# A change to a kernel

A Trainium2 kernel in Tile for eight cores. Each change is traced through the code before it is run; then its result is given, and at the end why.

## The inputs

From the reference program:

~~~python
D_MODEL = 1024
BATCH = 1
SEQ = 512
DEPTH = 1
D_RNN = D_MODEL
RNN_BLOCKS = 16
RNN_BLOCK_W = D_RNN // RNN_BLOCKS
CONV_W = 4
LRU_C = 8.0
HEAD_DIM = 64
N_Q_HEADS = D_MODEL // HEAD_DIM
N_KV_HEADS = 4
GQA_GROUP = N_Q_HEADS // N_KV_HEADS
WINDOW = 128
ATTN_BLOCK = WINDOW
ROPE_THETA = 10000.0
Q_W = N_Q_HEADS * HEAD_DIM
KV_W = N_KV_HEADS * HEAD_DIM
D_FF = 4 * D_MODEL
PLE_DIM = 256
NORM_EPS = 1e-6
IN_WIDTHS = [D_RNN, D_RNN, Q_W, KV_W, KV_W, D_MODEL, D_MODEL]
IN_TOTAL = int(sum(IN_WIDTHS))
SPLIT_IDX = [int(v) for v in np.cumsum(IN_WIDTHS)[:-1]]
kernel_name = 'hybrid_rglru_swa_sink_gated_block'
_drawn_inputs = setup_float32
def setup_float32(seed: int = 0) -> dict:
    key = jax.random.key(0)
    ks = jax.random.split(key, 24)
    f32 = jnp.float32
    L = DEPTH
    def nrm(k, shape, scale):
        return jax.random.normal(k, shape, f32) * scale
    u = jax.random.uniform(ks[10], (L, D_RNN), f32, minval=0.9, maxval=0.999)
    s_a = u ** (1.0 / LRU_C)
    lru_lambda = jnp.log(s_a) - jnp.log1p(-s_a)
    return {
        'x': nrm(ks[0], (BATCH, SEQ, D_MODEL), 1.0),
        'p': nrm(ks[1], (DEPTH, BATCH, SEQ, PLE_DIM), 1.0),
        'g_mix': 1.0 + nrm(ks[2], (L, D_MODEL), 0.02),
        'w_in': nrm(ks[3], (L, D_MODEL, IN_TOTAL), D_MODEL ** -0.5),
        'conv_w': nrm(ks[4], (L, CONV_W, D_RNN), CONV_W ** -0.5),
        'conv_b': nrm(ks[5], (L, D_RNN), 0.01),
        'w_rg': nrm(ks[6], (L, RNN_BLOCKS, RNN_BLOCK_W, RNN_BLOCK_W), RNN_BLOCK_W ** -0.5),
        'b_rg': nrm(ks[7], (L, D_RNN), 0.01),
        'w_ig': nrm(ks[8], (L, RNN_BLOCKS, RNN_BLOCK_W, RNN_BLOCK_W), RNN_BLOCK_W ** -0.5),
        'b_ig': nrm(ks[9], (L, D_RNN), 0.01),
        'lru_lambda': lru_lambda,
        'w_rnn_proj': nrm(ks[11], (L, D_RNN, D_MODEL), D_RNN ** -0.5),
        'q_gain': 1.0 + nrm(ks[12], (L, HEAD_DIM), 0.02),
        'k_gain': 1.0 + nrm(ks[13], (L, HEAD_DIM), 0.02),
        'sinks': nrm(ks[14], (L, N_Q_HEADS), 0.5),
        'w_attn_proj': nrm(ks[15], (L, Q_W, D_MODEL), Q_W ** -0.5),
        'w_out': nrm(ks[16], (L, D_MODEL, D_MODEL), D_MODEL ** -0.5),
        'g_mlp': 1.0 + nrm(ks[17], (L, D_MODEL), 0.02),
        'w_up': nrm(ks[18], (L, D_MODEL, D_FF), D_MODEL ** -0.5),
        'w_down': nrm(ks[19], (L, D_FF, D_MODEL), D_FF ** -0.5),
        'g_ple': 1.0 + nrm(ks[20], (L, D_MODEL), 0.02),
        'w_ple_gate': nrm(ks[21], (L, D_MODEL, D_MODEL), D_MODEL ** -0.5),
        'w_ple_proj': nrm(ks[22], (L, PLE_DIM, D_MODEL), PLE_DIM ** -0.5),
    }
def setup_float32(seed=0):
    import zlib
    import numpy as np
    out = dict(_drawn_inputs(seed))
    spreads = {}
    factors = {'g_mix': 7.687,
     'conv_b': 9.256,
     'b_rg': 57.987,
     'b_ig': 51.896,
     'q_gain': 8.0,
     'k_gain': 8.0,
     'sinks': 64.0,
     'g_mlp': 17.072,
     'g_ple': 200.0,
     'w_ple_gate': 29.144,
     'p': 8.0,
     'w_ple_proj': 8.0}
    for name, (base, spread) in spreads.items():
        noise = np.random.default_rng([zlib.crc32(name.encode()), seed]).standard_normal(out[name].shape)
        drawn = base * np.exp(spread * noise) if base else spread * noise
        out[name] = __import__('jax').numpy.asarray(drawn.astype(out[name].dtype))
    for name, factor in factors.items():
        out[name] = (out[name] * factor).astype(out[name].dtype)
    return out
def setup_inputs():
    return {k: jnp.asarray(v).astype(jnp.bfloat16) for k, v in setup_float32(0).items()}
~~~

## The kernel

This version passes the check below.

~~~python
import numpy as np
import concourse.bass as bass
import concourse.tile as tile
from concourse import mybir
from concourse.masks import make_identity
AF = mybir.ActivationFunctionType
ALU = mybir.AluOpType
AX = mybir.AxisListType
BF = mybir.dt.bfloat16
F32 = mybir.dt.float32
ALL = ("core_a", "core_b", "hbm")
GROUPS = [list(range(8))]
EPS = 1e-6
NEG = -1e30
def input_shard_spec():
    return {
        "x": (None, ALL, None),
        "conv_w": (None, None, ALL),
        "conv_b": (None, ALL),
        "w_rg": (None, ALL, None, None),
        "b_rg": (None, ALL),
        "w_ig": (None, ALL, None, None),
        "b_ig": (None, ALL),
        "lru_lambda": (None, ALL),
        "w_rnn_proj": (None, None, ALL),
        "sinks": (None, ALL),
        "w_attn_proj": (None, None, ALL),
        "w_out": (None, None, ALL),
        "g_mlp": (None, ALL),
        "w_up": (None, None, ALL),
        "w_down": (None, ALL, None),
        "g_ple": (None, ALL),
        "w_ple_gate": (None, None, ALL),
        "w_ple_proj": (None, None, ALL),
    }
def _tables():
    inv = 10000.0 ** (-np.arange(0, 64, 2, dtype=np.float32) / np.float32(64))
    ang = np.arange(512, dtype=np.float32)[:, None] * inv[None, :].astype(np.float32)
    c, s = np.cos(ang).astype(np.float32), np.sin(ang).astype(np.float32)
    both = np.stack([c.reshape(4, 128, 32), s.reshape(4, 128, 32)], 0)
    return np.ascontiguousarray(both.transpose(2, 0, 1, 3).reshape(128, 256))
def kernel(tc, ins, outs):
    nc = tc.nc
    out = outs[0]
    V, S, G, T = nc.vector, nc.scalar, nc.gpsimd, nc.tensor
    ET = mybir.EngineType
    table = nc.inline_tensor(_tables())
    with (
        tc.tile_pool(name="w", bufs=1) as wp,
        tc.tile_pool(name="ex", bufs=1) as xp,
        tc.tile_pool(name="sb", bufs=1) as sp,
        tc.tile_pool(name="tmp", bufs=2) as tp,
        tc.tile_pool(name="ps", bufs=1, space=bass.MemoryType.PSUM) as pp,
    ):
        ring = [0]
        def bank(name, b, shape=(128, 512), dt=F32):
            return pp.tile(list(shape), dt, name=name, tag=f"b{b}", bufs=1)
        def mm(name, shape=(128, 512), dt=F32):
            ring[0] += 1
            return bank(name, ring[0] % 6, shape, dt)
        def tps(name, shape=(128, 1024)):
            return pp.tile(list(shape), BF, name=name, tag="tp", bufs=2)
        def sb(name, shape, dt=F32):
            return sp.tile(list(shape), dt, name=name)
        xh = [xp.tile([128, 4, 8, 64], BF, name=f"xh{c}") for c in range(2)]
        xo = xp.tile([64, 8, 128], BF, name="xo")
        CH = ((0, 128), (128, 256), (256, 512))
        u_all, m_all, h_all = ([xp.tile([128, 8, hi - lo], BF, name=f"{n}_all{c}") for c, (lo, hi) in enumerate(CH)]
                               for n in "umh")
        o_all = [xp.tile([128, 8, 256], BF, name=f"o_all{c}") for c in range(2)]
        s1_all = [xp.tile([128, 8, 2], F32, name=f"s1_all{c}") for c in range(2)]
        d_all = [xp.tile([128, 8, 128], BF, name=f"d_all{t}") for t in range(4)]
        x2_all = [xp.tile([128, 8, 128], BF, name=f"x2_all{t}") for t in range(4)]
        s2_all = [xp.tile([128, 8, 1], F32, name=f"s2_all{t}") for t in range(4)]
        y_all = [xp.tile([128, 8, 128], BF, name=f"y_all{t}") for t in range(4)]
        shared = xh + [xo] + u_all + o_all + m_all + h_all + s1_all + d_all + x2_all + s2_all + y_all
        xs = sb("xs", (128, 512), BF)
        gmb = sb("gmb", (128, 512), BF)
        nc.sync.dma_start(out=xs[:], in_=ins["x"][0].rearrange("t (h c) -> h t c", h=2))
        nc.sync.dma_start(out=gmb[:], in_=ins["g_mix"][0].rearrange("(h c) -> h c", h=2).unsqueeze(1).broadcast_to([2, 64, 512]))
        pid = nc.scalar.partition_id()
        w_in = ins["w_in"][0]
        def cols(dst, start, n, eng):
            eng.dma_start(out=dst, in_=w_in[:, bass.ds(start, n)].rearrange("(k p) f -> p k f", p=128))
        wx, wg, wga, wgb = (wp.tile([128, 8, 128], BF, name=n) for n in ("wx", "wg", "wga", "wgb"))
        wqkv = wp.tile([128, 8, 256], BF, name="wqkv")
        cols(wx[:], pid * 128, 128, nc.scalar)
        cols(wqkv[:, :, 0:128], pid * 128 + 2048, 128, nc.scalar)
        wkv = w_in[:, 3072:3584].rearrange("(k p) (a f) -> p k a f", p=128, a=2)
        gain = sb("gain", (128, 2, 64), BF)
        nc.sync.dma_start(out=gain[:, 0, :], in_=ins["q_gain"][0:1, :].broadcast_to([128, 64]))
        nc.sync.dma_start(out=gain[:, 1, :], in_=ins["k_gain"][0:1, :].broadcast_to([128, 64]))
        tab = sb("tab", (128, 2, 4, 32))
        nc.sync.dma_start(out=tab[:].rearrange("p a t d -> p (a t d)"), in_=table[:, :])
        vec = sb("vec", (10, 128), BF)
        for i, n in enumerate(("g_mlp", "g_ple")):
            nc.sync.dma_start(out=vec[8 + i:9 + i, :], in_=ins[n][0:1, :])
        wgs = sb("wgs", (128, 2, 64), BF)
        sink_b = sb("sink_b", (128, 2), BF)
        xt = sb("xt", (64, 8, 128), BF)
        idb = sb("idb", (128, 128), BF)
        onec = sb("onec", (128, 1))
        pm = sb("pm", (128, 2, 64))
        mhalf = sb("mhalf", (128, 6))
        zero = sb("zero", (128, 128), BF)
        v_sb = sb("v_sb", (128, 4, 65), BF)
        V.memset(zero[:], 0.0)
        epsc = sb("epsc", (128, 1))
        V.memset(epsc[:], EPS)
        V.memset(mhalf[:], -0.5)
        V.memset(onec[:], 1.0)
        oneb = sb("oneb", (128, 1), BF)
        V.memset(oneb[:], 1.0)
        one8 = sb("one8", (128, 8))
        V.memset(one8[:], 1.0)
        V.memset(v_sb[:, :, 64:65], 1.0)
        with tc.collective(
            replica_groups=GROUPS, sems=len(shared), shared_outs=[a[:] for a in shared]
        ) as cc, tc.manual_schedule(engines={ET.PE, ET.Activation, ET.DVE, ET.Pool, ET.SP}):
            sem = dict(zip([a.name for a in shared], cc.sems))
            def exchange(dst, src, **pattern):
                inc = cc.remote_dma_broadcast_einops(dst[:], src, remote_sem=sem[dst.name], **pattern)
                cc.wait_inc(sem[dst.name], inc, acquire=[dst[:]])
            def gather(dst, src):
                exchange(dst, src, repeat="R p f -> S p R f")
            def a2a(dst, src):
                exchange(dst, src, rearrange="R p S f -> S p R f")
            make_identity(nc, idb[:])
            for i, n in enumerate(("conv_b", "b_rg", "b_ig", "lru_lambda")):
                G.dma_start(out=vec[i:i + 1, :], in_=ins[n][0:1, :])
            G.dma_start(out=vec[4:8, :], in_=ins["conv_w"][0])
            G.dma_start(out=wgs[:, 0, :], in_=ins["w_rg"][0].rearrange("b i j -> (b i) j"))
            G.dma_start(out=wgs[:, 1, :], in_=ins["w_ig"][0].rearrange("b i j -> (b i) j"))
            G.dma_start(out=sink_b[:], in_=ins["sinks"][0:1, :].broadcast_to([128, 2]))
            dum = sb("dum", (128, 1))
            S.activation(dum[:], onec[:], AF.Sqrt)
            wps = bank("warm", 5)
            def spin(n):
                w = wps
                for i in range(n):
                    T.matmul(w[:, 0:128], zero[:], zero[:], start=True, stop=True)
            ssx = sb("ssx", (128, 1))
            jx = tp.tile([128, 512], BF, name="jx", bufs=1)
            V.tensor_tensor_reduce(out=jx[:], in0=xs[:], in1=xs[:], scale=1.0, scalar=0.0,
                                   op0=ALU.mult, op1=ALU.add, accum_out=ssx[:])
            for h in range(2):
                hs = slice(64 * h, 64 * h + 64)
                V.tensor_copy(pm[hs, :, :], idb[hs, hs].unsqueeze(1).broadcast_to([64, 2, 64]))
            sxp = bank("sxp", 0, (128, 1))
            spin(12)
            T.matmul(sxp[:], pm[:].rearrange("p a b -> p (a b)"), ssx[:], start=True, stop=True)
            rx = sb("rx", (128, 1))
            S.activation(rx[:], sxp[:], AF.Sqrt, scale=1.0 / 1024, bias=epsc[:])
            V.reciprocal(rx[:], rx[:])
            spin(9)
            hx = sb("hx", (128, 512), BF)
            hxT = [sb(f"hxT{c}", (128, 4, 64), BF) for c in range(2)]
            for c in range(2):
                cs = slice(256 * c, 256 * c + 256)
                V.scalar_tensor_tensor(out=hx[:, cs], in0=xs[:, cs], scalar=rx[:], in1=gmb[:, cs],
                                       op0=ALU.mult, op1=ALU.mult)
            for c in range(2):
                hps = tps(f"hps{c}", (128, 256))
                for j in range(2):
                    T.transpose(hps[:, 128 * j:128 * j + 128], hx[:, 256 * c + 128 * j:256 * c + 128 * j + 128], idb[:])
                V.tensor_copy(hxT[c][:].rearrange("p a b -> p (a b)"), hps[:])
                exchange(xh[c], hxT[c][:], repeat="R p c t -> S p c R t")
            G.memset(wqkv[0:1, 0, 128:129], 0.0)
            pid2 = nc.sync.partition_id()
            for a in range(2):
                nc.sync.dma_start(out=wqkv[:, :, 128 + 64 * a:192 + 64 * a],
                                  in_=wkv[:, :, a, bass.ds((pid2 // 2) * 64, 64)])
            cols(wg[:], pid2 * 128 + 1024, 128, nc.sync)
            cols(wga[:], pid2 * 128 + 3584, 128, nc.sync)
            cols(wgb[:], pid2 * 128 + 4608, 128, nc.sync)
            nc.sync.dma_start(out=xt[:].rearrange("p s f -> p (s f)"), in_=ins["x"][0])
            p_sb = sb("p_sb", (128, 4, 256), BF)
            nc.sync.dma_start(out=p_sb[:], in_=ins["p"][0, 0].rearrange("(t p) f -> p t f", p=128))
            def load_w(name, key, n, k=8):
                w = wp.tile([128, k, n], BF, name=name)
                nc.sync.dma_start(out=w[:], in_=ins[key][0].rearrange("(k p) f -> p k f", p=128))
                return w
            wpp = load_w("wpp", "w_ple_proj", 128, 2)
            wrp = load_w("wrp", "w_rnn_proj", 128)
            wap = load_w("wap", "w_attn_proj", 128)
            wo = load_w("wo", "w_out", 128)
            wu = load_w("wu", "w_up", 512)
            wd = wp.tile([128, 4, 1024], BF, name="wd")
            wd_in = ins["w_down"][0].rearrange("(k p) f -> p k f", p=128)
            wpg = wp.tile([128, 8, 128], BF, name="wpg")
            spin(10)
            hT = {}
            for c in range(2):
                for j in range(2):
                    for h in range(2):
                        hT[4 * h + 2 * c + j] = xh[c][:, 2 * j + h].rearrange("p r t -> p (r t)")
            KO = [0, 4, 1, 5, 2, 6, 3, 7]
            vps = tps("vps", (128, 10))
            T.transpose(vps[:], vec[:], idb[0:10, 0:10])
            spin(10)
            cv = sb("cv", (128, 10))
            sp_ = sb("sp_", (128, 1))
            hb = sb("hb", (128, 2))
            c8 = sb("c8", (128, 1))
            gq = sb("gq", (128, 2, 64))
            V.tensor_scalar(out=gq[:, 0, :], in0=gain[:, 0, :], scalar1=0.125, scalar2=None, op0=ALU.mult)
            V.tensor_copy(gq[:, 1, :], gain[:, 1, :])
            gn = sb("gn", (128, 2, 32))
            V.tensor_scalar(out=gn[:], in0=gq[:, :, 32:64], scalar1=-1.0, scalar2=None, op0=ALU.mult)
            rc = sb("rc", (128, 4, 3, 64))
            rs = sb("rs", (128, 4, 3, 64))
            for h, g in ((0, 0), (1, 0), (2, 1)):
                bc = [128, 4, 32]
                V.tensor_mul(rc[:, :, h, 0:32], tab[:, 0], gq[:, g:g + 1, 0:32].broadcast_to(bc))
                V.tensor_mul(rc[:, :, h, 32:64], tab[:, 0], gq[:, g:g + 1, 32:64].broadcast_to(bc))
                V.tensor_mul(rs[:, :, h, 0:32], tab[:, 1], gn[:, g:g + 1, :].broadcast_to(bc))
                V.tensor_mul(rs[:, :, h, 32:64], tab[:, 1], gq[:, g:g + 1, 0:32].broadcast_to(bc))
                if h == 0:
                    V.tensor_copy(cv[:], vps[:])
                    V.tensor_scalar(out=hb[:], in0=cv[:, 1:3], scalar1=0.5, scalar2=None, op0=ALU.mult)
                    S.activation(sp_[:], cv[:, 3:4], AF.Softplus, scale=-1.0)
                    S.activation(dum[:], sp_[:], AF.Tanh)
            V.tensor_scalar(out=c8[:], in0=sp_[:], scalar1=-8.0, scalar2=None, op0=ALU.mult)
            sink = sb("sink", (128, 2, 2))
            nsink = sb("nsink", (128, 2, 2))
            V.tensor_copy(sink[:], sink_b[:].unsqueeze(1).broadcast_to([128, 2, 2]))
            V.tensor_scalar(out=nsink[:], in0=sink[:], scalar1=-1.0, scalar2=None, op0=ALU.mult)
            id2 = sb("id2", (64, 64), BF)
            V.tensor_scalar(out=id2[:], in0=idb[0:64, 0:64], scalar1=2.0, scalar2=None, op0=ALU.mult)
            gh = sb("gh", (128, 1))
            V.tensor_scalar(out=gh[:], in0=cv[:, 8:9], scalar1=0.5, scalar2=None, op0=ALU.mult)
            wrg, wig = sb("wrg", (128, 128), BF), sb("wig", (128, 128), BF)
            for w, i in ((wrg, 0), (wig, 1)):
                G.memset(w[:], 0.0)
                for b in range(2):
                    G.tensor_copy(w[64 * b:64 * b + 64, 64 * b:64 * b + 64], wgs[64 * b:64 * b + 64, i, :])
            mask = sb("mask", (128, 2, 128))
            G.memset(mask[:], 0.0)
            G.affine_select(out=mask[:, 0, :], in_=mask[:, 0, :], compare_op=ALU.is_ge, fill=NEG, base=-1,
                            pattern=[[1, 128]], channel_multiplier=-1)
            G.affine_select(out=mask[:, 1, :], in_=mask[:, 1, :], compare_op=ALU.is_ge, fill=NEG, base=0,
                            pattern=[[-1, 128]], channel_multiplier=1)
            def z_part(ps, w, ks):
                for k in ks:
                    T.matmul(ps[:], w[:, k, :], hT[k], start=(k == KO[0]), stop=(k == KO[-1]))
            qps_ = [bank(f"qkv{i}", 1 + i, (128, 2, 256)) for i in range(2)]
            def qkv_mm(p, i, ks):
                t = 2 * p + i
                for k in ks:
                    T.matmul(qps_[p][:, i, :], hT[k][:, t * 128:(t + 1) * 128], wqkv[:, k, :],
                             start=(i == 0 and k == KO[0]), stop=(i == 1 and k == KO[-1]))
            zx = bank("zx", 0)
            z_part(zx, wx, KO[:4])
            z_part(zx, wx, KO[4:])
            for lo in (0, 128):
                for t in range(2):
                    for k in KO:
                        T.matmul(qps_[0][:, t, lo:lo + 128], hT[k][:, t * 128:(t + 1) * 128], wqkv[:, k, lo:lo + 128],
                                 start=(lo == 0 and t == 0 and k == KO[0]), stop=(lo == 128 and t == 1 and k == KO[-1]))
            qkv_mm(1, 0, KO)
            xc = sb("xc", (128, 512))
            S.activation(xc[:], zx[:], AF.Identity, scale=cv[:, 7:8], bias=cv[:, 0:1])
            xcb = sb("xcb", (128, 512), BF)
            for d in range(1, 4):
                dst = xc if d < 3 else xcb
                V.scalar_tensor_tensor(out=dst[:, d:512], in0=zx[:, 0:512 - d], scalar=cv[:, 7 - d:8 - d],
                                       in1=xc[:, d:512], op0=ALU.mult, op1=ALU.add)
                if d == 2:
                    G.tensor_copy(xcb[:, 0:3], xc[:, 0:3])
            qT = sb("qT", (128, 4, 128), BF)
            kT = sb("kT", (128, 4, 128), BF)
            rq_, ro_ = {}, {}
            def qk_square(p):
                ps = qps_[p]
                sq = tp.tile([128, 6, 64], F32, name="sq")
                S.activation(sq[:].rearrange("p (a b) d -> p a (b d)", a=2), ps[:, :, 0:192], AF.Square)
                return sq
            def v_copy(p):
                S.activation(v_sb[:, 2 * p:2 * p + 2, 0:64], qps_[p][:, :, 192:256], AF.Copy)
            def qk_sum(p, sq):
                ss = tp.tile([128, 6], F32, name="ss")
                V.tensor_reduce(out=ss[:], in_=sq[:], axis=AX.X, op=ALU.add)
                rq = tp.tile([128, 2, 3], F32, name="rq")
                rq_[p] = rq
                ss_[p] = ss
                if p == 0:
                    k_rstd(0)
            ss_ = {}
            def k_rstd(p):
                rq, ss = rq_[p], ss_[p]
                rf = rq[:].rearrange("p a b -> p (a b)")
                G.tensor_scalar(out=rf, in0=ss[:], scalar1=1.0 / 64, scalar2=EPS, op0=ALU.mult, op1=ALU.add)
                G.tensor_tensor(out=rq[:, :, 2], in0=rq[:, :, 2], in1=mhalf[:, 0:2], op=ALU.pow)
            def q_rstd(p):
                rq = rq_[p]
                G.tensor_tensor(out=rq[:, :, 0:2], in0=rq[:, :, 0:2],
                                in1=mhalf[:, 0:4].rearrange("p (a b) -> p a b", a=2), op=ALU.pow)
            def rope_t1(p):
                t1 = tp.tile([128, 2, 3, 64], F32, name="t1")
                t2 = tp.tile([128, 2, 3, 64], F32, name="t2")
                qr = tp.tile([128, 2, 3, 64], BF, name="qr")
                ro_[p] = (t1, t2, qr)
                V.tensor_mul(t1[:], qps_[p][:, :, 0:192].rearrange("p t (h d) -> p t h d", h=3),
                             rc[:, 2 * p:2 * p + 2])
            def rope_t2(p, halves=(0, 1)):
                t1, t2, qr = ro_[p]
                ps = qps_[p][:, :, 0:192].rearrange("p t (h d) -> p t h d", h=3)
                ts_ = slice(2 * p, 2 * p + 2)
                for a in halves:
                    lo, hi = 32 * a, 32 - 32 * a
                    V.tensor_mul(t2[:, :, :, lo:lo + 32], ps[:, :, :, hi:hi + 32], rs[:, ts_, :, lo:lo + 32])
            def q_add(p):
                t1, t2, qr = ro_[p]
                V.tensor_add(qr[:, :, 0:2, :], t1[:, :, 0:2, :], t2[:, :, 0:2, :])
            def k_scale(p):
                t1, t2, qr = ro_[p]
                G.tensor_add(t1[:, :, 2, :], t1[:, :, 2, :], t2[:, :, 2, :])
                G.tensor_mul(qr[:, :, 2, :], t1[:, :, 2, :], rq_[p][:, :, 2:3].broadcast_to([128, 2, 64]))
            def q_T(p):
                t1, t2, qr = ro_[p]
                qps = tps(f"qps{p}", (128, 2, 128))
                for i in range(2):
                    T.transpose(qps[:, i, :], qr[:, i, 0:2, :].rearrange("p h d -> p (h d)"), idb[:])
                kq_[p] = [(qT, qps)]
            def k_T(p):
                t1, t2, qr = ro_[p]
                kps = tps(f"kps{p}", (128, 2, 128))
                for i in range(2):
                    for h in range(2):
                        T.transpose(kps[64 * h:64 * h + 64, i, :], qr[:, i, 2, :], idb[:])
                kq_[p].append((kT, kps))
            kq_ = {}
            def kq_copy(p, which=(0, 1)):
                for w in which:
                    dst, src = kq_[p][w]
                    V.tensor_copy(dst[:, 2 * p:2 * p + 2, :], src[:])
            s_, pb_, es_ = {}, {}, {}
            def scores(c):
                ss_ = []
                for h in range(2):
                    hs = slice(64 * h, 64 * h + 64)
                    sps = bank(f"sps{c}{h}", h + c, (128, 2, 256))
                    for i in range(2):
                        n = 2 * c + i
                        if n == 0:
                            T.matmul(sps[:, 0, 128:256], qT[hs, 0, :], kT[hs, 0, :], start=True, stop=True)
                        else:
                            T.matmul(sps[:, i, :], qT[hs, n, :], kT[hs, n - 1:n + 1, :].rearrange("p a b -> p (a b)"),
                                     start=True, stop=True)
                    ss_.append(sps)
                s_[c] = ss_
            mx_ = {}
            def max_i(c, i):
                if i == 0:
                    mx_[c] = (tp.tile([128, 2, 2], F32, name="mx"), tp.tile([128, 2, 2, 256], F32, name="sv"))
                mx, sv = mx_[c]
                for h in range(2):
                    lo = 128 if 2 * c + i == 0 else 0
                    V.tensor_tensor_reduce(out=sv[:, i, h, lo:256], in0=s_[c][h][:, i, lo:256],
                                           in1=mask[:].rearrange("p a b -> p (a b)")[:, lo:256],
                                           scale=1.0, scalar=NEG, op0=ALU.add, op1=ALU.max,
                                           accum_out=mx[:, i, h:h + 1])
            def max_fin(c, fill=(None, None)):
                mx, sv = mx_[c]
                nm = tp.tile([128, 2, 2], F32, name="nm")
                V.scalar_tensor_tensor(out=nm[:], in0=mx[:], scalar=-1.0, in1=rq_[c][:, :, 0:2],
                                       op0=ALU.mult, op1=ALU.mult)
                if fill[0]:
                    fill[0]()
                V.tensor_tensor(out=nm[:], in0=nm[:], in1=nsink[:], op=ALU.min)
                if fill[1]:
                    fill[1]()
                ea = tp.tile([128, 2, 2], F32, name="ea")
                V.tensor_add(ea[:], nm[:], sink[:])
                s_[c] = (sv, nm, ea)
            def exps(c):
                sv, nm, ea = s_[c]
                pb = tp.tile([128, 2, 2, 256], BF, name="pb")
                for i in range(2):
                    for h in range(2):
                        lo = 128 if 2 * c + i == 0 else 0
                        S.activation(pb[:, i, h, lo:256], sv[:, i, h, lo:256], AF.Exp, bias=nm[:, i, h:h + 1],
                                     scale=rq_[c][:, i, h:h + 1])
                S.activation(ea[:], ea[:], AF.Exp)
                pb_[c] = pb
            o_sb = [sb(f"o_sb{c}", (128, 256), BF) for c in range(2)]
            pT_s = {}
            def p_T(c, parts=(0, 1)):
                pb = pb_[c]
                if 0 in parts:
                    pT_s[c] = tp.tile([128, 2, 2, 2, 128], BF, name="pT")
                pT = pT_s[c]
                for i in parts:
                    lo = 1 if 2 * c + i == 0 else 0
                    pps = tps(f"pps{c}{i}", (128, 2, 2, 128))
                    for h in range(2):
                        for a in range(lo, 2):
                            T.transpose(pps[:, h, a, :], pb[:, i, h, a * 128:(a + 1) * 128], idb[:])
                    V.tensor_copy(pT[:, i, :, lo:2, :], pps[:, :, lo:2, :])
            ops_ = {}
            def pv_mm(c):
                pT = pT_s[c]
                ops = bank("ops0", 0, (128, 2, 2, 65)) if c == 0 else mm("ops1", (128, 2, 2, 65))
                for i in range(2):
                    n = 2 * c + i
                    for h in range(2):
                        for a in range(1 if n == 0 else 0, 2):
                            T.matmul(ops[:, i, h, :], pT[:, i, h, a, :], v_sb[:, n - 1 + a, :],
                                     start=(a == 1 if n == 0 else a == 0), stop=(a == 1))
                ops_[c] = ops
            def pv_out(c):
                ops = ops_[c]
                ea = s_[c][2]
                den = tp.tile([128, 2, 2], F32, name="den")
                V.tensor_add(den[:], ops[:, :, :, 64], ea[:])
                V.reciprocal(den[:], den[:])
                ot = tp.tile([128, 2, 2, 64], BF, name="ot")
                V.tensor_mul(ot[:], ops[:, :, :, 0:64], den[:].unsqueeze(3).broadcast_to([128, 2, 2, 64]))
                ot_[c] = ot
            ot_ = {}
            otp_ = {}
            def o_T_mm(c):
                ot = ot_[c]
                otp = tps(f"otp{c}", (128, 2, 128))
                for i in range(2):
                    T.transpose(otp[:, i, :], ot[:, i].rearrange("p h d -> p (h d)"), idb[:])
                otp_[c] = otp
            def o_T(c):
                V.tensor_copy(o_sb[c][:], otp_[c][:].rearrange("p a b -> p (a b)"))
            eh = sb("eh", (128, 4, 128))
            def embed():
                pT_ = sb("pT_", (128, 2, 512), BF)
                ps = tps("ptp", (128, 2, 512))
                for k in range(2):
                    for t in range(4):
                        T.transpose(ps[:, k, t * 128:(t + 1) * 128], p_sb[:, t, k * 128:(k + 1) * 128], idb[:])
                return pT_, ps
            def embed_b():
                eps_ = bank("eps", 0)
                for t in range(4):
                    for k in range(2):
                        T.matmul(eps_[:, t * 128:(t + 1) * 128], pT_[:, k, t * 128:(t + 1) * 128], wpp[:, k, :],
                                 start=(k == 0), stop=(k == 1))
                S.activation(eh[:].rearrange("p t c -> p (t c)"), eps_[:], AF.Copy, scale=0.5)
            sq0 = qk_square(0)
            v_copy(0)
            gr, gi = bank("gr", 3), bank("gi", 4)
            T.matmul(gr[:], wrg[:], xcb[:], start=True, stop=True)
            T.matmul(gi[:], wig[:], xcb[:], start=True, stop=True)
            qkv_mm(1, 1, KO)
            qk_sum(0, sq0)
            thr, thi = sb("thr", (128, 512)), sb("thi", (128, 512))
            S.activation(thr[:], gr[:], AF.Tanh, bias=hb[:, 0:1], scale=0.5)
            a2 = sb("a2", (128, 512))
            S.activation(a2[:], thr[:], AF.Exp, bias=c8[:], scale=c8[:])
            hm = thr
            av = a2
            bt = thi
            zg = bank("zg", 5)
            rope_t1(0)
            rope_t2(0)
            q_add(0)
            k_scale(0)
            q_T(0)
            kq_copy(0, (0,))
            V.tensor_scalar(out=hm[:], in0=a2[:], scalar1=1.0, scalar2=-1e-30, op0=ALU.subtract, op1=ALU.min)
            z_part(zg, wg, KO[:1])
            k_T(0)
            kq_copy(0, (1,))
            q_rstd(0)
            z_part(zg, wg, KO[1:3])
            scores(0)
            z_part(zg, wg, KO[3:])
            S.activation(av[:], a2[:], AF.Sqrt)
            S.activation(hm[:], hm[:], AF.Sqrt, scale=-0.25)
            rope_t1(1)
            max_i(0, 0)
            max_i(0, 1)
            max_fin(0, (lambda: rope_t2(1, (0,)), lambda: rope_t2(1, (1,))))
            q_add(1)
            exps(0)
            S.activation(thi[:], gi[:], AF.Tanh, bias=hb[:, 1:2], scale=0.5)
            gl = sb("gl", (128, 512))
            S.activation(gl[:], zg[:], AF.Square, scale=float(np.sqrt(0.044715)))
            sq1_ = qk_square(1)
            v_copy(1)
            zga, zgb = bank("zga", 3), bank("zgb", 4)
            z_part(zga, wga, KO[:4])
            q_T(1)
            p_T(0, (0,))
            kq_copy(1, (0,))
            z_part(zga, wga, KO[4:6])
            p_T(0, (1,))
            V.scalar_tensor_tensor(out=bt[:], in0=thi[:], scalar=1.0, in1=xcb[:], op0=ALU.add, op1=ALU.mult)
            G.tensor_mul(bt[:], bt[:], hm[:])
            z_part(zga, wga, KO[6:])
            pv_mm(0)
            z_part(zgb, wgb, KO[:4])
            def gelu_tanh(c):
                cs = slice(256 * c, 256 * c + 256)
                V.scalar_tensor_tensor(out=gl[:, cs], in0=gl[:, cs], scalar=1.0, in1=zg[:, cs], op0=ALU.add, op1=ALU.mult)
                S.activation(gl[:, cs], gl[:, cs], AF.Tanh, scale=float(np.sqrt(2 / np.pi)))
            hr = xc
            u_sb = sb("u_sb", (128, 512), BF)
            def lru_out(c):
                cs = slice(256 * c, 256 * c + 256)
                V.tensor_tensor_scan(hr[:, cs], av[:, cs], bt[:, cs], 0.0 if c == 0 else hr[:, 255:256],
                                     op0=ALU.mult, op1=ALU.add)
            def gelu_out(c):
                cs = slice(256 * c, 256 * c + 256)
                V.scalar_tensor_tensor(out=gl[:, cs], in0=gl[:, cs], scalar=1.0, in1=zg[:, cs], op0=ALU.add, op1=ALU.mult)
            def u_out(c):
                cs = slice(256 * c, 256 * c + 256)
                V.scalar_tensor_tensor(out=u_sb[:, cs], in0=gl[:, cs], scalar=0.5, in1=hr[:, cs], op0=ALU.mult, op1=ALU.mult)
                for k, (lo, hi) in enumerate(CH):
                    if lo // 256 == c:
                        gather(u_all[k], u_sb[:, lo:hi])
            pv_out(0)
            qk_sum(1, sq1_)
            o_T_mm(0)
            o_T(0)
            gather(o_all[0], o_sb[0][:])
            k_rstd(1)
            k_scale(1)
            q_rstd(1)
            gelu_tanh(0)
            gelu_tanh(1)
            sga, sgb = sb("sga", (128, 512)), sb("sgb", (128, 512))
            S.activation(sga[:], zga[:], AF.Tanh, scale=0.5)
            z_part(zgb, wgb, KO[4:6])
            pT_, ptp = embed()
            S.activation(pT_[:], ptp[:], AF.Copy)
            z_part(zgb, wgb, KO[6:])
            k_T(1)
            lru_out(0)
            gelu_out(0)
            lru_out(1)
            u_out(0)
            gelu_out(1)
            kq_copy(1, (1,))
            scores(1)
            u_out(1)
            S.activation(sgb[:], zgb[:], AF.Tanh, scale=0.5)
            embed_b()
            a2a(xo, xt[:])
            max_i(1, 0)
            x1ps_ = {}
            m1_, m2_ = {}, {}
            def yb_mm(c):
                yb = bank("yb0", 3, (128, 256)) if c == 0 else mm("yb1", (128, 256))
                for r in range(8):
                    T.matmul(yb[:], wap[:, r, :], o_all[c][:, r, :], start=(r == 0), stop=(r == 7))
                m2 = tp.tile([128, 256], F32, name="m2")
                V.scalar_tensor_tensor(out=m2[:], in0=sgb[:, 256 * c:256 * c + 256], scalar=1.0, in1=yb[:],
                                       op0=ALU.add, op1=ALU.mult)
                m2_[c] = m2
            def ya_mm(c):
                lo, hi = CH[c]
                ya = bank(f"ya{c}", 4 + c, (128, hi - lo)) if c < 2 else bank("ya2", 4, (128, 256))
                for r in range(8):
                    T.matmul(ya[:], wrp[:, r, :], u_all[c][:, r, :], start=(r == 0), stop=(r == 7))
                m1 = sb(f"m1{c}", (128, hi - lo))
                V.scalar_tensor_tensor(out=m1[:], in0=sga[:, lo:hi], scalar=1.0, in1=ya[:],
                                       op0=ALU.add, op1=ALU.mult)
                m1_[c] = m1
            def merge(c):
                lo, hi = CH[c]
                mg = sb(f"mg{c}", (128, hi - lo), BF)
                V.tensor_add(mg[:], m1_[c][:], m2_[lo // 256][:, lo % 256:lo % 256 + hi - lo])
                gather(m_all[c], mg[:])
            def x1_id(c):
                lo, hi = CH[c]
                ps = bank(f"x1ps{c}", 3 * c, (128, hi - lo)) if c < 2 else mm("x1ps2", (128, 256))
                for i in range((hi - lo) // 64):
                    T.matmul(ps[:, i * 64:(i + 1) * 64], xo[:, lo // 64 + i, :], id2[:], start=(i == 0), stop=False)
                x1ps_[c] = ps
            x1b = sb("x1b", (128, 512), BF)
            sq1 = sb("sq1", (128, 512), BF)
            def out_proj(c):
                lo, hi = CH[c]
                ps = x1ps_[c]
                for r in range(8):
                    T.matmul(ps[:], wo[:, r, :], m_all[c][:, r, :], start=False, stop=(r == 7))
                hg = sb(f"hg{c}", (128, hi - lo), BF)
                V.tensor_scalar(out=hg[:], in0=ps[:], scalar1=gh[:], scalar2=None, op0=ALU.mult)
                gather(h_all[c], hg[:])
            def x1_keep(c):
                lo, hi = CH[c]
                S.activation(sq1[:, lo:hi], x1ps_[c][:], AF.Square, scale=0.5)
                V.tensor_scalar(out=x1b[:, lo:hi], in0=x1ps_[c][:], scalar1=0.5, scalar2=None, op0=ALU.mult)
            def stats1(c):
                stp = mm(f"stp{c}", (128, 2))
                for i in range(2):
                    T.matmul(stp[:, i:i + 1], sq1[:, (2 * c + i) * 128:(2 * c + i + 1) * 128], oneb[:], start=True, stop=True)
                st = tp.tile([128, 2], F32, name="st")
                V.tensor_copy(st[:], stp[:])
                gather(s1_all[c], st[:])
            ff_ = [tp.tile([128, 4, 256], BF, name="ff") for c in range(2)]
            def up(c, ms):
                lo, hi = CH[c]
                ff = ff_[lo // 256]
                for m in ms:
                    ups = mm(f"ups{c}{m}", (128, hi - lo))
                    for r in range(8):
                        T.matmul(ups[:], wu[:, r, m * 128:(m + 1) * 128], h_all[c][:, r, :],
                                 start=(r == 0), stop=(r == 7))
                    rl = tp.tile([128, 256], F32, name="rl")
                    S.activation(rl[:, 0:hi - lo], ups[:], AF.Relu)
                    V.scalar_tensor_tensor(out=ff[:, m, lo % 256:lo % 256 + hi - lo], in0=ups[:], scalar=0.0,
                                           in1=rl[:, 0:hi - lo], op0=ALU.max, op1=ALU.mult)
            def rstd1(c):
                r1 = tp.tile([128, 2], F32, name="r1")
                V.tensor_reduce(out=r1[:], in_=s1_all[c][:].rearrange("p r t -> p t r"), axis=AX.X, op=ALU.add)
                V.tensor_scalar(out=r1[:], in0=r1[:], scalar1=1.0 / 1024, scalar2=EPS, op0=ALU.mult, op1=ALU.add)
                V.reciprocal(r1[:], r1[:])
                return r1
            def down(t, r1, mid=None):
                i = t % 2
                ff = ff_[t // 2]
                dsb = tp.tile([128, 8, 128], BF, name="dsb")
                df = dsb[:].rearrange("p s f -> p (s f)")
                for lo, hi in ((0, 512), (512, 1024)) if t < 3 else ((0, 512), (512, 768), (768, 1024)):
                    if lo and mid is not None:
                        mid()
                    dps = mm(f"dps{t}{lo}", (128, hi - lo))
                    for m in range(4):
                        T.matmul(dps[:], ff[:, m, i * 128:(i + 1) * 128], wd[:, m, lo:hi],
                                 start=(m == 0), stop=(m == 3))
                    if lo == 0 or hi == 768:
                        S.activation(df[:, lo:hi], dps[:], AF.Copy, scale=r1[:, i:i + 1])
                    else:
                        V.tensor_scalar(out=df[:, lo:hi], in0=dps[:], scalar1=r1[:, i:i + 1], scalar2=None,
                                        op0=ALU.mult)
                a2a(d_all[t], dsb[:])
            x2k_, xx_, gps_, r2_ = {}, {}, {}, {}
            dp_ = {}
            def pair(t, eng):
                dp = tp.tile([128, 4, 128], BF, name="dp")
                eng.tensor_tensor(out=dp[:], in0=d_all[t][:, 0:4, :], in1=d_all[t][:, 4:8, :], op=ALU.add)
                dp_[t] = (dp, 4)
            def quad(t, eng):
                dq = tp.tile([128, 2, 128], BF, name="dq")
                eng.tensor_tensor(out=dq[:], in0=dp_[t][0][:, 0:2, :], in1=dp_[t][0][:, 2:4, :], op=ALU.add)
                dp_[t] = (dq, 2)
            def sum_mm(t):
                ts_ = slice(t * 128, (t + 1) * 128)
                d, n = dp_[t] if t in dp_ else (d_all[t], 8)
                xx = mm(f"xx{t}", (128, 128))
                T.matmul(xx[:], idb[:], x1b[:, ts_], start=True, stop=False)
                for r in range(n):
                    T.matmul(xx[:], d[:, r, :], idb[:], start=False, stop=(r == n - 1))
                xy = mm(f"xy{t}", (128, 128))
                T.matmul(xy[:], x1b[:, ts_], idb[:], start=True, stop=False)
                for r in range(n):
                    T.matmul(xy[:], idb[:], d[:, r, :], start=False, stop=(r == n - 1))
                xx_[t] = (xx, xy)
            def sum_out(t):
                xx, xy = xx_[t]
                x2g = tp.tile([128, 128], BF, name="x2g")
                V.tensor_scalar(out=x2g[:], in0=xx[:], scalar1=cv[:, 9:10], scalar2=None, op0=ALU.mult)
                gather(x2_all[t], x2g[:])
                jk = tp.tile([128, 128], F32, name="jk")
                st2 = tp.tile([128, 1], F32, name="st2")
                S.activation(jk[:], xy[:], AF.Square, accum_out=st2[:])
                gather(s2_all[t], st2[:])
            def keep(t):
                x2k = tp.tile([128, 128], F32, name="x2k", bufs=4)
                V.tensor_copy(x2k[:], xx_[t][1][:])
                x2k_[t] = x2k
            def gate_mm(t):
                gps = mm(f"gps{t}", (128, 128))
                for r in range(8):
                    T.matmul(gps[:], x2_all[t][:, r, :], wpg[:, r, :], start=(r == 0), stop=(r == 7))
                gps_[t] = gps
            def rstd2(t):
                r2 = tp.tile([128, 1], F32, name="r2", bufs=4)
                j2 = tp.tile([128, 8], F32, name="j2")
                V.tensor_tensor_reduce(out=j2[:], in0=s2_all[t][:].rearrange("p r t -> p (r t)"), in1=one8[:],
                                       scale=4.0 / 1024, scalar=4.0 * EPS, op0=ALU.mult, op1=ALU.add,
                                       accum_out=r2[:])
                G.tensor_tensor(out=r2[:], in0=r2[:], in1=mhalf[:, 0:1], op=ALU.pow)
                r2_[t] = r2
            th_ = {}
            def gate_th(t):
                th = tp.tile([128, 128], F32, name="th")
                S.activation(th[:], gps_[t][:], AF.Tanh, scale=r2_[t][:])
                th_[t] = th
            def gate_out(t):
                th = th_[t]
                V.scalar_tensor_tensor(out=th[:], in0=th[:], scalar=1.0, in1=eh[:, t, :], op0=ALU.add, op1=ALU.mult)
                yo = tp.tile([128, 128], BF, name="yo")
                V.tensor_add(yo[:], th[:], x2k_[t][:])
                gather(y_all[t], yo[:])
            def store(t):
                nc.sync.dma_start(out=out[0, t * 128:(t + 1) * 128, :],
                                  in_=y_all[t][:].rearrange("p r f -> p (r f)"))
            yb_mm(0)
            ya_mm(0)
            merge(0)
            ya_mm(1)
            merge(1)
            G.memset(wd[0:1, 0, 0:1], 0.0)
            nc.sync.dma_start(out=wd[:, 0:1, :], in_=wd_in[:, 0:1, :])
            max_i(1, 1)
            max_fin(1)
            exps(1)
            x1_id(0)
            x1_id(1)
            ya_mm(2)
            out_proj(0)
            p_T(1, (0,))
            out_proj(1)
            p_T(1, (1,))
            pv_mm(1)
            pv_out(1)
            up(0, range(1))
            o_T_mm(1)
            o_T(1)
            gather(o_all[1], o_sb[1][:])
            G.memset(wd[0:1, 1, 0:1], 0.0)
            nc.sync.dma_start(out=wd[:, 1:4, :], in_=wd_in[:, 1:4, :])
            x1_keep(0)
            x1_keep(1)
            up(0, range(1, 2))
            stats1(0)
            up(0, range(2, 4))
            yb_mm(1)
            merge(2)
            G.memset(wpg[0:1, 0, 0:1], 0.0)
            nc.sync.dma_start(out=wpg[:], in_=ins["w_ple_gate"][0].rearrange("(k p) f -> p k f", p=128))
            up(1, range(4))
            r10 = rstd1(0)
            def proj2():
                x1_id(2)
                out_proj(2)
            down(0, r10, proj2)
            x1_keep(2)
            down(1, r10)
            stats1(1)
            pair(0, G)
            quad(0, G)
            up(2, range(4))
            pair(1, G)
            quad(1, G)
            r11 = rstd1(1)
            sum_mm(0)
            sum_out(0)
            keep(0)
            down(2, r11)
            sum_mm(1)
            sum_out(1)
            keep(1)
            rstd2(0)
            down(3, r11)
            pair(2, V)
            gate_mm(0)
            gate_th(0)
            rstd2(1)
            gate_out(0)
            gate_mm(1)
            gate_th(1)
            sum_mm(2)
            sum_out(2)
            keep(2)
            sum_mm(3)
            sum_out(3)
            gate_out(1)
            rstd2(2)
            gate_mm(2)
            gate_th(2)
            store(0)
            keep(3)
            rstd2(3)
            gate_out(2)
            store(1)
            gate_mm(3)
            gate_th(3)
            gate_out(3)
            store(2)
            store(3)
~~~

## The check

Each version is built for the chip and then run in the instruction-level simulator with its race detector on. The run must end, and the outputs must be finite and agree with the reference within bounds. A version can fail by a data race, a semaphore race, a deadlock, NaN or inf, wrong values, a read of memory that it has not written, or a refusal by the build. The simulator fills memory that was never written with NaN and refuses most reads of bytes that still belong to an earlier tile. Tile gives a tile its slot at its first write; tiles of one tag take their slots in the order in which the code first writes them, while other ready work may be reordered; a deadlock over slots is found when the kernel is built. The race detector takes semaphore waits and drains, with what follows from them, as order. Queue order serves between TensorE's matmuls and transposes, except in the row-tile case below; on another engine it does not order a compute instruction's write after an earlier compute instruction's read, whatever the distance. It also counts as data races, when nothing orders them, two engines on one PSUM bank and 32-partition quadrant, reads included; two matmuls from different row tiles of one tiling mode into one bank and quadrant; and two Pool instructions in which different Q7 cores both read or both write the same 16 partitions, the cores being counted from each operand's start partition. A wait on an engine's compute instruction covers its earlier compute instructions. Most reads of SBUF or PSUM bytes last written under another tensor's name are refused, padding included.

## Change 1, to the kernel above

~~~diff
--- before.py
+++ after.py
@@ -521,29 +521,29 @@
             o_T(0)
             gather(o_all[0], o_sb[0][:])
             k_rstd(1)
-            k_scale(1)
-            q_rstd(1)
             gelu_tanh(0)
-            gelu_tanh(1)
             sga, sgb = sb("sga", (128, 512)), sb("sgb", (128, 512))
             S.activation(sga[:], zga[:], AF.Tanh, scale=0.5)
             z_part(zgb, wgb, KO[4:6])
             pT_, ptp = embed()
             S.activation(pT_[:], ptp[:], AF.Copy)
             z_part(zgb, wgb, KO[6:])
-            k_T(1)
+            def spinb(b, n):
+                w = bank("spin", b)
+                for i in range(n):
+                    T.matmul(w[:, 0:128], zero[:], zero[:], start=True, stop=True)
+            spinb(0, 14)
             lru_out(0)
             gelu_out(0)
+            u_out(0)
+            gelu_tanh(1)
             lru_out(1)
-            u_out(0)
             gelu_out(1)
-            kq_copy(1, (1,))
-            scores(1)
+            S.activation(sgb[:], zgb[:], AF.Tanh, scale=0.5)
             u_out(1)
-            S.activation(sgb[:], zgb[:], AF.Tanh, scale=0.5)
-            embed_b()
+            k_scale(1)
+            q_rstd(1)
             a2a(xo, xt[:])
-            max_i(1, 0)
             x1ps_ = {}
             m1_, m2_ = {}, {}
             def yb_mm(c):
@@ -695,25 +695,33 @@
                 nc.sync.dma_start(out=out[0, t * 128:(t + 1) * 128, :],
                                   in_=y_all[t][:].rearrange("p r f -> p (r f)"))
             yb_mm(0)
+            k_T(1)
+            kq_copy(1, (1,))
             ya_mm(0)
             merge(0)
+            scores(1)
             ya_mm(1)
             merge(1)
             G.memset(wd[0:1, 0, 0:1], 0.0)
             nc.sync.dma_start(out=wd[:, 0:1, :], in_=wd_in[:, 0:1, :])
+            embed_b()
+            max_i(1, 0)
             max_i(1, 1)
             max_fin(1)
             exps(1)
+            spinb(0, 6)
             x1_id(0)
             x1_id(1)
+            out_proj(0)
             ya_mm(2)
-            out_proj(0)
+            out_proj(1)
             p_T(1, (0,))
-            out_proj(1)
+            up(0, range(1))
             p_T(1, (1,))
+            up(0, range(1, 2))
             pv_mm(1)
             pv_out(1)
-            up(0, range(1))
+            up(0, range(2, 3))
             o_T_mm(1)
             o_T(1)
             gather(o_all[1], o_sb[1][:])
@@ -721,9 +729,8 @@
             nc.sync.dma_start(out=wd[:, 1:4, :], in_=wd_in[:, 1:4, :])
             x1_keep(0)
             x1_keep(1)
-            up(0, range(1, 2))
             stats1(0)
-            up(0, range(2, 4))
+            up(0, range(3, 4))
             yb_mm(1)
             merge(2)
             G.memset(wpg[0:1, 0, 0:1], 0.0)
~~~

### Trace

1. The diff, hunk by hunk.
 - Hunk 1a: `k_scale(1)` and `q_rstd(1)` (Pool) move after `u_out(1)`. `gelu_tanh(1)`, `u_out(0)` and the `sgb` Tanh move.
 - Hunk 1b: `k_T(1)`, `kq_copy(1, (1,))`, `scores(1)`, `embed_b()` and `max_i(1, 0)` leave this place (tags tp, b1, b2, b0). New `spinb(0, 14)` writes a tile "spin" on tag b0.
 - Hunk 2a: `k_T(1)`/`kq_copy` go after `yb_mm(0)`, `scores(1)` after `merge(0)`, `embed_b()` and `max_i(1, 0)` before `max_i(1, 1)`. `spinb(0, 6)` comes before `x1_id(0)`.
 - Hunk 2b: `out_proj(0)` precedes `ya_mm(2)`. `up(0, …)` is cut into m=0, 1, 2, 3, interleaved with `p_T(1)`, `pv_mm(1)` and `stats1(0)`. This alters the order of `mm()` calls, hence of `ring[0] % 6`.

2. Is `k_scale(1)` still before its reader? It writes `qr[:, :, 2, :]`; `k_T(1)` reads it after `yb_mm(0)`, later in the text. `rq_[1]` comes from `k_rstd(1)`, left in place; `q_rstd(1)` still precedes `max_fin(1)`. `gelu_tanh(1)` still precedes `gelu_out(1)`, and `gelu_out(0)` precedes `u_out(0)`. The `hr` carry from `lru_out(0)` precedes `lru_out(1)`. `sgb` is written before `yb_mm(0)` reads it. Closed.

3. `spinb(0, 14)`: the previous b0 tile is `ops0`, whose readers are the two DVE lines of `pv_out(0)`, already issued. Operands `zero` are bf16, set by `V.memset(zero[:], 0.0)`. The spin tile has no reader, so its release needs only PE. Next on b0 is `eps_`, read by the `eh` activation, then `spinb(0, 6)`, then `x1ps0`. No writer on b0 there waits for a later instruction. Closed.

4. Tag tp, two slots, in order: `otp0`, `ptp`, `kps1`, `pps10`, `pps11`, `otp1`. `kps1` needs `otp0` freed by `o_T(0)`; `pps10` needs `ptp` freed by `S.activation(pT_[:], ptp[:], AF.Copy)`. Both come earlier. `scores(1)` uses `h + c` = b1 and b2: `sps01` was read by `max_i(0, *)`, and `qps_[1]` by `qk_square(1)`, `v_copy(1)`, `rope_t1(1)` and `rope_t2(1)`, all earlier. Closed.

5. The ring. Does every `mm()` tile land on a bank whose earlier tile is read earlier in the text? No `mm()` call precedes `up(0, range(1))`: `yb_mm(0)`, `ya_mm(0..2)` and `x1_id(0..1)` all use `bank`. Before the change: `ops1` ring 1 → b1, `ups00` 2 → b2, then `x1_keep(0)`, `x1_keep(1)`, then `ups01` 3 → b3.
 After: `ups00` 1 → b1, `ups01` 2 → b2, `ops1` 3 → b3, `ups02` 4 → b4, `stp0` 5 → b5, `ups03` 6 → b0, `yb1` 7 → b1.
 - b1 and b2 held `sps10`/`sps11`, read by `max_i(1, *)`: free.
 - b4 held `ya2`, read inside `ya_mm(2)`: free.
 - b5 held `ya1`: free. b0 held `x1ps0`, read by `x1_keep(0)` before `ups03`: free.
 - b3 is the question.

6. Who holds b3 when `pv_mm(1)` writes `ops1`? `bank(f"x1ps{c}", 3 * c, …)` with c=1 gives b3, and tags b0 to b5 have `bufs=1`. `x1ps1` is read in `out_proj(1)` by the `hg` line, and again by `x1_keep(1)`: `S.activation(sq1[:, lo:hi], x1ps_[c][:], AF.Square, scale=0.5)` and `V.tensor_scalar(out=x1b[:, lo:hi], in0=x1ps_[c][:], …)`. Both stand after `pv_mm(1)`, `pv_out(1)` and `o_T(1)`.
 The first matmul into `ops1` therefore waits for the DVE read in `x1_keep(1)`. On DVE, that read stands behind `V.tensor_add(den[:], ops[:, :, :, 64], ea[:])` of `pv_out(1)`, which waits for `ops1`. The loop is PE `pv_mm(1)` → DVE `x1_keep(1)` → DVE `pv_out(1)` → PE `pv_mm(1)`.

7. Could the DVE read move ahead? The block is under `tc.manual_schedule(engines={ET.PE, ET.Activation, ET.DVE, ET.Pool, ET.SP})`, which names DVE and PE, so the written order is taken as the queue order. The Trainium skill's PSUM page states that VectorE's queue is strict FIFO, so the engine cannot skip the waiting `den` add. The cycle stands.

8. Remaining places: `ff_` slices of `up(0, m)` are disjoint in m, and all four are written before `down(0, …)`. `wd` loads are unchanged in order relative to `down`. `yb1` on b1 follows the `rl`/`ff` reads of `ups00`. No second fault appears.

9. The single fault is the b3 slot cycle from the shifted ring: `ops1` displaces `x1ps1` before its last readers. It does not depend on timing, and slots are resolved at build, so a deadlock is forecast there. The remaining doubt is whether the manual schedule lets `x1_keep(1)` be hoisted.

Verdict before the run: it deadlocks (chance of passing: 7 in 100).

### Result

The version deadlocked.

~~~text
concourse.bass_interp.DeadlockException: Deadlock detected!
Tile ops1_784 (needed by I-785, InstMatmult from kernel.py::408) is waiting for a slot of tag 'b3' of pool 'ps' (bufs=1); all of that tag's slots are held by x1ps1_709.
If the tiles on a line above must be live at the same time, raise bufs= for their tag or give some of them another tag.
Core 0, ins I-786, InstMatmult from kernel.py::408 deadlocked waiting for instruction I-785, InstMatmult from kernel.py::408 to start in instruction I-786
Core 0, ins I-787, InstMatmult from kernel.py::408 deadlocked waiting for instruction I-786, InstMatmult from kernel.py::408 to start in instruction I-787
Core 0, ins I-791, InstMatmult from kernel.py::408 deadlocked waiting for instruction I-790, InstMatmult from kernels/tile_own_a
~~~

## Trying a fix

Step 6 found this: the message's ops1_784, needed by I-785, waits for tag b3 held by x1ps1_709. `x1_keep(1)` has to supply its last reads before `pv_mm(1)`; moving only ops1 to another bank would put ups02 on b3, still too early.

~~~diff
--- before.py
+++ after.py
@@ -720,4 +720,5 @@
             p_T(1, (1,))
             up(0, range(1, 2))
+            x1_keep(1)
             pv_mm(1)
             pv_out(1)
@@ -729,5 +730,4 @@
             nc.sync.dma_start(out=wd[:, 1:4, :], in_=wd_in[:, 1:4, :])
             x1_keep(0)
-            x1_keep(1)
             stats1(0)
             up(0, range(3, 4))
~~~

Both readers of x1ps1 now need only `out_proj(1)`, so b3 is freed ahead of `pv_out(1)` on DVE. The ring numbers do not change: ups02 takes b4, stp0 b5, ups03 b0 after `x1_keep(0)`, yb1 b1. `stats1(0)` still follows both halves of sq1. No tile or space is added. The remaining risk is a race or slot fault elsewhere in the moved lines that the deadlock hid; the recount shows none. Chance of passing: 88 in 100.

The patched version passed the check.

The pass confirms that reading `x1ps1` out before `pv_mm(1)` frees b3; the patched version was not run on a chip. The patch cures the fault and keeps the change. That `x1_keep(1)` "has to" come before `pv_mm(1)` is too strict: by the rule below it may also stand between `pv_mm(1)` and `pv_out(1)`, which is untested. Moving `p_T(1, (1,))` and `pv_mm(1)` back ahead of `up(0, range(1))` would not be enough: `ups01` would then be the third ring tile and would take b3 ahead of `x1_keep(1)`. "Both readers" "need only `out_proj(1)`" is false: its `hg` line is a third reader, and the DVE read also queues behind `p_T(1)` and `up`.

## Why change 1 failed

A tile on a tag with `bufs=1` can be written only once every reader of the tag's previous tile is done, so none of those readers may stand, on its engine, behind a read of the new tile or behind anything else that waits for its first write. The Activation read in `x1_keep(1)` was caught in the second way: it stood behind the Relu of `ups02`, whose matmuls stand behind those of `ops1` on PE. The slot rule and the order kept by `tc.manual_schedule` give this. Before the change, `ops1` was the first ring tile, on b1, and the first ring tile on b3 was `ups01`, written after `x1_keep(1)`.

On a chip. The build stops while the instructions are being ordered, so no program exists and nothing reaches a chip.

The trace in hindsight. Steps 5 and 6 decided it: their recount of the ring after the change holds against the code, as does the place of the last reads of `x1ps1`.

Step 7 rested on an inference about `tc.manual_schedule`, and step 9 left open whether `x1_keep(1)` could be hoisted; the deadlock settles that it was not. Step 8 named no second fault, and the pass of the patched version showed none.

To carry over. When calls that draw banks from a shared counter are reordered, recount the bank of every later call, and check that the last read of each bank's earlier tile stands, on its engine, before any instruction that waits for the new tile, directly or through work queued behind its first write.
